# A change to a kernel

A Trainium2 kernel in raw Bass. Each change is traced through the code before it is run; then its result is given, and at the end why.

## The inputs

From the reference program:

~~~python
D_MODEL = 1024
BATCH = 1
SEQ = 128
DEPTH = 2
DEC_BATCH = 1
DEC_SEQ = 256
PAST_LEN = 128
GRID_W = 64
N_EVEN = (DEPTH + 1) // 2
N_ODD = DEPTH // 2
EPS = 1e-6
GN_EPS = 64e-5
ROPE_BASE = 10000.0
Q_BLOCK = 128
H_A = 4
DK_A = 64
DV_A = 128
ALPHA_RANK = 16
GATE_NORM = 16.0
CHUNK = 64
H_B = 8
N_B = 64
W_LORA = 64
A_LORA = 64
G_LORA = 128
H_C = 8
Q_RANK = 256
KV_RANK = 128
NOPE_C = 64
ROPE_C = 32
DV_C = 64
H_D = 4
DH_D = 64
DV_D = 128
N_EXPERTS = 16
N_GROUPS = 4
EXPERTS_PER_GROUP = N_EXPERTS // N_GROUPS
TOP_K = 2
D_FF_EXPERT = 512
MIX_WIDTH = H_A * DV_A + H_B * N_B
EVEN_SPLITS = (H_A * DK_A, H_A * DK_A, H_A * DV_A, H_A * DV_A, 2 * ALPHA_RANK,
               H_B * N_B, H_B * N_B, H_B * N_B, 2 * W_LORA, 2 * A_LORA, G_LORA)
ODD_SPLITS = (Q_RANK, KV_RANK, ROPE_C, H_D * 2 * DH_D, H_D * 2 * DH_D, H_D * DV_D)
EVEN_COLS = sum(EVEN_SPLITS)
ODD_COLS = sum(ODD_SPLITS)
kernel_name = 'hybrid_diffusion_prefix_trunk_step'
~~~

The reference program's inputs, by name, type and shape:

~~~text
x_prompt: float32 [1, 128, 1024]
x_sample: float32 [1, 256, 1024]
state_gla: float32 [1, 1, 2, 4, 64, 128]
state_rwkv: float32 [1, 1, 2, 8, 64, 64]
cache_mla_ckv: float32 [1, 1, 128, 128]
cache_mla_krope: float32 [1, 1, 128, 32]
cache_diff_k: float32 [1, 1, 4, 2, 128, 64]
cache_diff_v: float32 [1, 1, 4, 128, 128]
c: float32 [1, 1024]
c_ctx: float32 [1024]
norm_g: float32 [2, 2, 1024]
w_mod: float32 [2, 1024, 6144]
b_mod: float32 [2, 6144]
ev_w_in: float32 [1, 1024, 3488]
gla_a_up: float32 [1, 2, 16, 256]
gla_a_b: float32 [1, 2, 256]
gla_o_g: float32 [1, 128]
rw_w0: float32 [1, 2, 512]
rw_w2: float32 [1, 2, 64, 512]
rw_a0: float32 [1, 2, 512]
rw_a2: float32 [1, 2, 64, 512]
rw_g2: float32 [1, 128, 512]
rw_kk: float32 [1, 512]
rw_ka: float32 [1, 512]
rw_rk: float32 [1, 8, 64]
rw_gn_g: float32 [1, 512]
rw_gn_b: float32 [1, 512]
ev_w_out: float32 [1, 1024, 1024]
od_w_in: float32 [1, 1024, 1952]
mla_qa_g: float32 [1, 256]
mla_q_up: float32 [1, 256, 768]
mla_kva_g: float32 [1, 128]
mla_kv_up: float32 [1, 128, 1024]
mla_qn_g: float32 [1, 96]
mla_kn_g: float32 [1, 96]
diff_qn_g: float32 [1, 64]
diff_kn_g: float32 [1, 64]
diff_lam: float32 [1, 4, 64]
diff_subln_g: float32 [1, 128]
od_w_out: float32 [1, 1024, 1024]
moe_w_router: float32 [1024, 16]
moe_b_router: float32 [16]
moe_w_gate: float32 [2, 16, 1024, 512]
moe_w_up: float32 [2, 16, 1024, 512]
moe_w_down: float32 [2, 16, 512, 1024]
~~~

## The kernel

This version passes the check below. Parts that the changes do not touch are left out, as marked.

~~~python
import math
from contextlib import ExitStack
# ... lines 3 to 8 stand in the diff
P = 128
D = 1024
KD = D // P
TILES = 3
NTOK = TILES * P
# ... lines 14 to 16 left out
NE = 16
FF = 512
KF = FF // P
SLOTS = 3
CHUNK = KD * 512
EQ, EK_, EV, EG, EAL, ER, EKB, EVB, EWL, EAA, EGL, EVEN = 0, 256, 512, 1024, 1536, 1568, 2080, 2592, 3104, 3232, 3360, 3488
# ... lines 23 to 27 left out
_at = 0
for _n, _w in [("ident", 128), ("lt", 128), ("le", 128), ("gt", 128), ("ge", 128), ("half", 2),
               ("lvl0", 768), ("lvl1", 768), ("sel", 256), ("bdg", 256), ("bdr", 128), ("tie", 16),
               ("cosc", 64), ("sinc", 64), ("cosd", 128), ("sind", 128), ("one", 1)]:
# ... lines 32 to 37 stand in the diff
for _n, _w in [("gla_a_b", 512), ("rw_w0", 1024), ("rw_a0", 1024), ("rw_kk", 512), ("rw_ka", 512), ("rw_rk", 512)]:
    _R[_n] = (_at, _w)
    _at += _w
NROW_E = _at
_at = 0
for _n, _w in [("rw_gn_g", 512), ("rw_gn_b", 512), ("gla_o_g", 128)]:
# ... lines 44 to 46 left out
_at = 0
for _n, _w in [("mla_qa_g", 256), ("mla_kva_g", 128), ("mla_qn_g", 96), ("mla_kn_g", 96), ("diff_qn_g", 64),
               ("diff_kn_g", 64), ("diff_lam", 256), ("diff_subln_g", 128)]:
# ... lines 50 to 52 left out
def bc(ap, axis, n):
    a = ap.unsqueeze(axis)
    shape = list(a.shape)
    shape[axis] = n
    return a.broadcast_to(shape)
def build(nc, io, known):
    seen = {}
    count = {"pe": 0, "act": 0, "dve": 0, "pool": 0}
    with ExitStack() as ctx:
        def sb(name, cols, rows=P):
            return ctx.enter_context(nc.sbuf_tensor(name, [rows, cols], F32))
        sems = {}
        def sem(name):
            if name not in sems:
                sems[name] = ctx.enter_context(nc.semaphore(name))
            return sems[name]
        for e in count:
            sem(e)
        def tick(engine, *name):
            count[engine] += 1
            if name:
                seen[name] = (engine, count[engine])
            return sem(engine), 1
        def when(*name):
            engine, value = known.get(name, ("pe", 1)) if known is not None else ("pe", 1)
            if known and name not in known:
                raise KeyError(name)
            return sem(engine), value
        def end(engine, stage):
            seen[("end", engine, stage)] = (engine, count[engine])
        def meet(eng, me, stage, others=("pe", "act", "dve")):
            for e in others:
                if e != me:
                    s, value = when("end", e, stage)
                    if value > 0:
                        eng.wait_ge(s, value)
        PB = ctx.enter_context(nc.psum_tensor("PB", [P, 8, 512], F32))
# ... lines 90 to 93 left out
        ring = sb("ring", SLOTS * CHUNK)
        gate = sb("gate", 2 * 2 * D)
        modT = sb("modT", 96)
        mulA = sb("mulA", 2 * KD * 2)
        scT = sb("scT", 16)
# ... lines 99 to 105 stand in the diff
            s, w = _C[name]
            return cst[:, s + lo:s + (w if n is None else lo + n)]
        xv = x[:, :].rearrange("p (t d) -> p t d", t=TILES)
        hTv = hT[:, :].rearrange("p (k n) -> p k n", k=KD)
        slot = [ring[:, s * CHUNK:(s + 1) * CHUNK].rearrange("p (k n) -> p k n", k=KD) for s in range(SLOTS)]
        slot_dn = [ring[:, s * CHUNK:(s + 1) * CHUNK].rearrange("p (k n) -> p k n", k=KF) for s in range(SLOTS)]
        gatev = gate[:, :].rearrange("p (c s d) -> p c s d", c=2, s=2)
# ... lines 113 to 115 left out
        def carve(at):
            pos = [at]
            def take(words):
                a = pos[0]
                pos[0] += words
                assert pos[0] <= arena_words, pos[0]
                return arena[:, a:a + words]
            return take
        take = carve(0)
        E = take(2 * EVEN).rearrange("p (t n) -> p t n", t=2)
        rowsE = take(NROW_E)
        oG = take(2 * 512).rearrange("p (t n) -> p t n", t=2)
# ... lines 128 to 143 left out
        aup = take(512)
        w2 = take(512)
# ... lines 146 to 151 stand in the diff
        rowb = xn[0:2, :]
        take = carve(0)
# ... lines 154 to 169 left out
        qup = u0.rearrange("p (k n) -> p k n", k=2)
        prob = take(2 * 384).rearrange("p (b n) -> p b n", b=2)
# ... lines 172 to 181 stand in the diff
        stream = [("mod", (0, n), ("modp", 0, n)) for n in range(12)]
        stream += [("mix", MIX_EIN + n, ("ein", 0, n)) for n in range(7)]
        stream += [("mix", MIX_EIN + n, ("ein", 1, n)) for n in range(7)]
        stream += [("mix", MIX_EOUT + n, ("outp", 0, n)) for n in range(2)]
        first = len(stream)
# ... lines 187 to 212 stand in the diff
            owner = [None] * SLOTS
            def load(kind, src, name):
                s = where[name]
                if owner[s] is not None:
                    sp.wait_ge(*when(*owner[s]))
# ... lines 218 to 243 stand in the diff
        @block.gpsimd
        def _(pool):
            def dma(dst, src, name):
                pool.dma_start(dst, src).then_inc(sem(name), 16)
# ... lines 248 to 279 left out
            pool.wait_ge(sem("st_gla"), 8 * 16)
            pool.wait_ge(sem("st_rwkv"), 16 * 16)
# ... lines 282 to 284 left out
            for d in range(2):
                for h in range(4):
                    r = 64 * (h % 2)
                    dma(SG[r:r + 64, d, h // 2, 128 * (h % 2):128 * (h % 2) + 128], io["state_gla"][d, h], "ld_sg")
                for h in range(8):
# ... lines 290 to 295 stand in the diff
                    dma(gatev[:, c, s, :], io["b_gate"][1, s].partition_broadcast(P), "ld_bgate")
# ... lines 297 to 310 left out
            for h in range(4):
# ... lines 312 to 317 stand in the diff
            pool.wait_ge(sem("st_y"), TILES * 16)
        @block.tensor
        def _(pe):
            reader = [None] * 8
            def claim(b, *name):
                if reader[b] is not None:
                    pe.wait_ge(*when(*reader[b]))
                reader[b] = name
            def mm(out, lhsT, rhs, start=True, stop=True, **k):
                return nc.tensor.matmul(out, lhsT, rhs, start=start, stop=stop, **k)
            def tp(out, in_, n=P):
                return nc.tensor.transpose(out, in_, ident[0:n, 0:n])
            def chunk_landed(*name):
                pe.wait_ge(w_land[where[name]], landed[name])
                return slot[where[name]]
            def mods(l):
                def post(n):
                    pe.wait_ge(*when("modrow", l, n))
                    row = rowb[0:2, 512 * (n % 2):512 * (n % 2) + 512]
                    if n // 2 in (2, 5):
                        for c in range(2):
                            claim(2 + c, "gadd", l, n, c)
                            mm(PB[:, 2 + c, :], C("sel", 128 * c, 128)[0:2, :], row).then_inc(*tick("pe", "gb", l, n, c))
# ... lines 341 to 382 left out
            def gla(g, i, d):
# ... lines 384 to 387 left out
                mm(PB[:, 0, 0:256], loT[0:32, i, 3, :], aup[0:32, 256 * d:256 * d + 256]).then_inc(*tick("pe", "za", *u))
# ... lines 389 to 447 left out
            def rwkv_half(g, i, d, hf):
# ... lines 449 to 498 left out
                for n, c in enumerate((0, 1) if d == 0 else (1, 0)):
                    r = CH * c
                    if n:
                        pe.wait_ge(*when("S", *u, 0))
# ... lines 503 to 538 left out
            def states_T(name, src, wait):
                pe.wait_ge(*when(*wait)) if isinstance(wait, tuple) else pe.wait_ge(sem(wait), 16 * 16)
# ... lines 541 to 545 left out
            def even_out(g, i, t):
                pe.wait_ge(sem("ld_late"), 32 * (g + 1))
                claim(5, "omix", g, i)
                mm(PB[:, 5, :], loT[:, i, 2, :], g2w).then_inc(*tick("pe", "gm", g, i))
# ... lines 550 to 557 left out
            def router(l):
                pe.wait_ge(sem("ld_router"), 32)
# ... lines 560 to 563 left out
                for t in range(TILES):
                    for k in range(KD):
# ... lines 566 to 599 stand in the diff
                    claim(0, "cqT", t)
# ... lines 601 to 604 left out
                pe.wait_ge(sem("ld_odd"), 17 * 16)
                claim(1, "cqT", 3)
                tp(PB[:, 1, 0:128], cckv).then_inc(*tick("pe", "cT", 3))
# ... lines 608 to 641 left out
            def attend():
# ... lines 643 to 656 left out
                def scores(u):
                    q, kk, vs, n = operands(u)
                    claim(u % 2, "prob", u)
                    mm(PB[:, u % 2, 0:128 * n], q, kk).then_inc(*tick("pe", "sc", u))
# ... lines 661 to 738 left out
        def _(act):
            def step(ins, *name):
                ins.then_inc(*tick("act", *name))
                act.wait_ge(sem("act"), count["act"])
            def fn(out, in_, f, *name, **k):
                step(nc.scalar.activation(out, in_, f, **k), *name)
# ... lines 745 to 811 left out
            def even_out(g, i):
                act.wait_ge(*when("end", "dve", f"units{g}"))
# ... lines 814 to 827 stand in the diff
            for g, tiles in enumerate(((0,), (1, 2))):
# ... lines 829 to 843 left out
            for l in range(2):
                if l == 1:
# ... lines 846 to 861 left out
                    for u in range(48):
# ... lines 863 to 865 left out
                        if u >= 2:
                            act.wait_ge(*when("pT", u - 2))
                            act.wait_ge(*when("ov", u - 2))
# ... lines 869 to 873 left out
                end("act", f"mixer{l}")
# ... lines 875 to 881 stand in the diff
        def _(dve):
            V = nc.vector
            def step(ins, *name):
                ins.then_inc(*tick("dve", *name))
                dve.wait_ge(sem("dve"), count["dve"])
            def tt(out, a, b, op, *name):
                step(V.tensor_tensor(out, a, b, op), *name)
            def ts(out, a, s1, s2, op0, op1, *name):
                step(V.tensor_scalar(out, a, s1, s2, op0, op1) if op1 is not None else
                     V.tensor_scalar(out, a, s1, None, op0), *name)
            def stt(out, a, s, b, op0, op1, *name):
                step(V.scalar_tensor_tensor(out=out, in0=a, scalar=s, in1=b, op0=op0, op1=op1), *name)
            def cp(out, a, *name):
                step(V.tensor_copy(out, a), *name)
            def red(out, a, *name, op=ALU.add):
                step(V.tensor_reduce(out, a, AX.X, op), *name)
# ... lines 898 to 902 left out
            def mods(l):
                dve.wait_ge(sem("ld_bgate"), 16 * 4 * (l + 1))
                for n in range(12):
                    kind, half = n // 2, n % 2
# ... lines 907 to 943 left out
            def h8(ap, h=8):
                return ap.rearrange("p (h n) -> p h n", h=h)
# ... lines 946 to 1047 left out
            def even_out(g, i):
                dve.wait_ge(sem("ld_late"), 32 * (g + 1))
# ... lines 1050 to 1075 left out
            def residual(l):
                bank = 0
                for n in range(2):
                    for t in range(TILES):
# ... lines 1080 to 1082 left out
                        tt(tmp, PB[:, bank % 4, :], gv, ALU.mult, "outp", l, "evac", n, t)
                        xs = xv[:, t, 512 * n:512 * n + 512]
# ... lines 1085 to 1149 stand in the diff
                cos = bc(C("cos" + kind, w * (t - 1), w), 1, nh)
                sin = C("sin" + kind, w * (t - 1), w).rearrange("p (a b q) -> p a b q", a=2, b=2)
# ... lines 1152 to 1164 left out
            def odd_prepare():
                dve.wait_ge(sem("ld_odd"), 17 * 16)
# ... lines 1167 to 1238 left out
            def attend():
# ... lines 1240 to 1251 left out
                def out(u):
                    t, m = u // 16, u % 16
                    dve.wait_ge(*when("pv", u))
                    rec = small[:, 68:69]
# ... lines 1256 to 1266 left out
                for u in range(48):
# ... lines 1268 to 1272 left out
                    if u % 16 == 15:
# ... lines 1274 to 1276 left out
                        head_norm(od, h8(hd[:, 0:512], 4), 4, 128, R(rowsO, "diff_subln_g"), "dd", t)
                        ts(od, od, 1.0 - LAM_INIT, None, ALU.mult, None, "omix1", t)
# ... lines 1279 to 1286 stand in the diff
                if g == 1:
# ... lines 1288 to 1293 stand in the diff
                    step(V.memset(RH, 0.0))
                    step(V.memset(UU, 0.0))
                else:
                    dve.wait_ge(sem("ld_sg"), 8 * 16)
# ... lines 1298 to 1344 left out
def constants():
    import numpy as np
    a, b = np.arange(P)[:, None], np.arange(P)[None, :]
    same = (a // CH) == (b // CH)
    c = np.zeros((P, NCONST), np.float32)
    def put(name, v):
        s, w = _C[name]
        c[:, s:s + w] = v
    put("ident", a == b)
    put("lt", same & (a < b))
    put("le", same & (a <= b))
    put("gt", same & (a > b))
    put("ge", same & (a >= b))
    put("half", np.arange(P)[:, None] // CH == np.arange(2)[None, :])
    lv = np.concatenate([(a >> (v + 1) == b >> (v + 1)) & ((a >> v) % 2 == 0) & ((b >> v) % 2 == 1) for v in range(6)], 1)
    lv_t = np.concatenate([(a >> (v + 1) == b >> (v + 1)) & ((a >> v) % 2 == 1) & ((b >> v) % 2 == 0) for v in range(6)], 1)
    put("lvl0", lv)
    put("lvl1", lv_t)
    sel = np.zeros((P, 256))
    sel[0, 0:128] = 1
    sel[1, 128:256] = 1
    put("sel", sel)
    put("bdg", (a // 64) == (np.arange(256)[None, :] // 128))
# ... lines 1368 to 1373 stand in the diff
        tok = np.arange(256)
        ang_r = (tok // 64).astype(np.float32)[:, None] * inv
        ang_c = (tok % 64).astype(np.float32)[:, None] * inv
        ang = np.concatenate([ang_r, ang_r, ang_c, ang_c], -1).astype(np.float32)
        q = dim // 4
# ... lines 1379 to 1385 stand in the diff
        n = -(-w.shape[1] // 512) * 512
        w = np.concatenate([w, np.zeros((w.shape[0], n - w.shape[1]), w.dtype)], 1) if n != w.shape[1] else w
        return w.reshape(KD, P, n // 512, 512).transpose(2, 1, 0, 3).reshape(n // 512, P, CHUNK)
# ... lines 1389 to 1395 stand in the diff
    a["b_gate"] = np.stack([i["b_mod"][:, 2 * D:3 * D], i["b_mod"][:, 5 * D:6 * D]], 1)
# ... lines 1397 to 1423 left out
    io = {n: nc.dram_tensor(f"in_{n}", s, F32, kind="ExternalInput").ap() for n, s in shapes.items()}
    for n, s in _OUTS.items():
        io[n] = nc.dram_tensor(f"out_{n}", s, F32, kind="ExternalOutput").ap()
# ... lines 1427 to 1442 left out
~~~

## The check

Each version is built for the chip and then run in the instruction-level simulator with its race detector on. The run must end, and the outputs must be finite and agree with the reference within bounds. A version can fail by a data race, a semaphore race, a deadlock, NaN or inf, wrong values, a read of memory that it has not written, or a refusal by the build. The simulator fills memory that was never written with NaN and refuses most reads of bytes that still belong to an earlier tile.

## Change 1, to the kernel above

~~~diff
--- before.py
+++ after.py
@@ -3,6 +3,7 @@
 import concourse.bass as bass
 from concourse import mybir
 F32 = mybir.dt.float32
+I32 = mybir.dt.int32
 ALU = mybir.AluOpType
 ACT = mybir.ActivationFunctionType
 AX = mybir.AxisListType
@@ -32,6 +33,15 @@
     _C[_n] = (_at, _w)
     _at += _w
 NCONST = _at
+_M = {}
+_at = 0
+for _n, _w in [("earlier", 128), ("ones", 128), ("tri16", 256), ("row0", 16), ("extra", 80)]:
+    _M[_n] = (_at, _w)
+    _at += _w
+NMOE = _at
+CAP = P
+NX = (2 * NTOK - NE) // P
+ROWS = (NE + NX) * P
 COL_C, COL_NG, COL_BM, NCOL = 0, 16, 48, 144
 _R = {}
 _at = 0
@@ -99,7 +109,11 @@
         small = sb("small", 256)
         brout = sb("brout", 16)
         wrout = sb("wrout", KD * NE)
-        gates = sb("gates", TILES * NE)
+        gatek = sb("gatek", 2 * TILES)
+        rows_i = ctx.enter_context(nc.sbuf_tensor("rows_i", [P, 2 * TILES], I32))
+        xtab = ctx.enter_context(nc.sbuf_tensor("xtab", [P, 8], I32))
+        Xd = nc.dram_tensor("dispatched", (ROWS, D), F32, kind="Internal").ap()
+        Yd = nc.dram_tensor("expert_out", (ROWS, D), F32, kind="Internal").ap()
         arena_words = 26448
         arena = sb("arena", arena_words)
         def C(name, lo=0, n=None):
@@ -146,6 +160,7 @@
         a2 = take(512)
         rowsG = tokm.rearrange("p a n -> p (a n)")[:, 0:NROW_G]
         g2w = tokm[:, 3, :]
+        zeros = oG.rearrange("p t n -> p (t n)")
         tmpE = X4.rearrange("p h n -> p (h n)"), XT4.rearrange("p h n -> p (h n)"), T14.rearrange("p h n -> p (h n)")
         stg = G4
         xn = tokm.rearrange("p a n -> p (a n)")[:, 0:1024]
@@ -172,10 +187,24 @@
         probT = take(2 * 384).rearrange("p (b k n) -> p b k n", b=2, k=3)
         mix = u0[:, 0:1024]
         take = carve(0)
-        hid = take(2 * KF * NTOK).rearrange("p (b j n) -> p b j n", b=2, j=KF)
-        sil = take(4 * NTOK).rearrange("p (b n) -> p b n", b=4)
-        acc = take(TILES * D).rearrange("p (t d) -> p t d", t=TILES)
-        gcur = take(TILES)
+        slots_x = take(3 * CHUNK)
+        xb = take(2 * D).rearrange("p (b d) -> p b d", b=2)
+        xT = take(2 * D).rearrange("p (b n) -> p b n", b=2)
+        sil = take(2 * FF).rearrange("p (b n) -> p b n", b=2)
+        hid = take(2 * FF).rearrange("p (b n) -> p b n", b=2)
+        hidT = take(2 * FF).rearrange("p (b n) -> p b n", b=2)
+        yb = take(2 * D).rearrange("p (b d) -> p b d", b=2)
+        cmoe = take(NMOE)
+        route_w = take(1920)
+        mask = small[:, 176:224]
+        yg = slots_x[:, 0:6 * D].rearrange("p (c d) -> p c d", c=6)
+        assert 2 * D + 2 * FF == TILES * D
+        htok = arena[:, 3 * CHUNK + 2 * D:3 * CHUNK + 2 * D + TILES * D].rearrange("p (t d) -> p t d", t=TILES)
+        wslot = [[ring[:, m * CHUNK:(m + 1) * CHUNK] for m in range(3)],
+                 [slots_x[:, m * CHUNK:(m + 1) * CHUNK] for m in range(3)]]
+        def M(name):
+            a, w = _M[name]
+            return cmoe[:, a:a + w]
         def R(rows, name, lo=0, n=None):
             s, w = _R[name]
             return rows[:, s + lo:s + (w if n is None else lo + n)]
@@ -187,26 +216,42 @@
         stream += [("mod", (1, n), ("modp", 1, n)) for n in range(12)]
         stream += [("mix", MIX_OIN + n, ("oin", n)) for n in range(4)]
         stream += [("mix", MIX_OOUT + n, ("outp", 1, n)) for n in range(2)]
-        where, landed, before = {}, {}, []
-        cnt, pos = [0] * SLOTS, 0
+        where, landed = {}, {}
+        cnt = [0] * SLOTS
         for i, (kind, src, name) in enumerate(stream):
-            if i == first:
-                pos = 0
-                cnt = [c + NE for c in cnt]
-            s = pos % SLOTS
-            pos += 1
+            s = (i if i < first else i - first) % SLOTS
             cnt[s] += 1
             where[name], landed[name] = s, 16 * cnt[s]
-        base = [0, 0]
-        per = [sum(1 for n in stream[:first] if where[n[2]] == s) for s in range(SLOTS)]
-        per1 = [sum(1 for n in stream[first:] if where[n[2]] == s) for s in range(SLOTS)]
-        moe_base = [[16 * c for c in per], [16 * (a + NE + b) for a, b in zip(per, per1)]]
         w_land = [sem(f"w_landed{s}") for s in range(SLOTS)]
-        gu_done, silu_done, hid_done, dn_done, acc_done = (sem(n) for n in (
-            "gate_up_done", "silu_done", "hidden_done", "down_done", "acc_done"))
-        NJ = KF
-        ND = TILES * 2
-        CREDIT = 4
+        EARLY = 2
+        def steps(tag):
+            return {n: sem(f"{tag}_{n}") for n in (
+                "xT_p", "xT_a", "xT_v", "gu", "silu", "hid", "hT_p", "hT_v", "dn", "y_a", "y_v")}
+        def loop(S, base, stride, land, land_base, rows, stores):
+            return dict(S=S, base=base, k=stride, land=land, land_base=land_base, rows=rows, stores=stores)
+        def steps_of(L, step, i, c):
+            v = L["base"] + c + 1 + EARLY
+            return L["S"][step], (v if i is None else i * L["k"] + v)
+        def loads_of(L, sems, base, i, c):
+            v = base + 16 * (c // L["k"] + 1)
+            return sems, (v if i is None else i * 16 + v)
+        half = NE // 2
+        per = [sum(1 for n in stream[:first] if where[n[2]] == m) for m in range(SLOTS)]
+        per1 = [sum(1 for n in stream[first:] if where[n[2]] == m) for m in range(SLOTS)]
+        for n in stream[first:]:
+            landed[n[2]] += 16 * half
+        w_land1 = [sem(f"w_landed{m + 3}") for m in range(3)]
+        blk = steps("blk")
+        x_land = [sem(f"x_landed{b}") for b in range(2)]
+        y_st = [sem(f"y_stored{b}") for b in range(2)]
+        base_loop, extra_loop = [], []
+        for l in range(2):
+            ring_base = [16 * (per[m] + l * (half + per1[m])) for m in range(SLOTS)]
+            base_loop.append(loop(blk, l * NE, 2, [w_land, w_land1], [ring_base, [16 * half * l] * 3],
+                                  (x_land, 16 * half * l), (y_st, 16 * half * l + 16)))
+            ext = [sem(f"ext{l}_w_landed{m}") for m in range(3)]
+            extra_loop.append(loop(steps(f"ext{l}"), 0, 1, [ext], [[0] * 3],
+                                   ([sem(f"ext{l}_x_landed")], 0), ([sem(f"ext{l}_y_stored")], 16)))
         block = ctx.enter_context(nc.Block())
         @block.sync
         def _(sp):
@@ -218,26 +263,38 @@
                 owner[s] = name
                 dram = io["w_mod"][src[0], src[1]] if kind == "mod" else io["w_mix"][src]
                 sp.dma_start(ring[:, s * CHUNK:(s + 1) * CHUNK], dram).then_inc(w_land[s], 16)
-            def experts(layer):
-                for s in range(SLOTS):
-                    if owner[s] is not None:
-                        sp.wait_ge(*when(*owner[s]))
-                    owner[s] = None
-                with sp.Fori(0, NE) as i:
-                    sp.wait_ge(gu_done, i * NJ + layer * NE * NJ)
-                    for m in range(2):
-                        sp.dma_start(ring[:, m * CHUNK:(m + 1) * CHUNK],
-                                     io["w_moe"][layer][m][bass.ds(i, 1)].rearrange("e p n -> (e p) n"))\
-                            .then_inc(w_land[m], 16)
-                    sp.wait_ge(dn_done, i * ND + layer * NE * ND)
-                    sp.dma_start(ring[:, 2 * CHUNK:3 * CHUNK],
-                                 io["w_moe"][layer][2][bass.ds(i, 1)].rearrange("e p n -> (e p) n"))\
-                        .then_inc(w_land[2], 16)
+            def weights(L, l, i, c, b, e):
+                for m in range(3):
+                    sp.wait_ge(*steps_of(L, "gu" if m < 2 else "dn", i, c - L["k"]))
+                    sp.dma_start(wslot[b][m], io["w_moe"][l][m][bass.ds(e, 1)].rearrange("e p n -> (e p) n"))\
+                        .then_inc(L["land"][b][m], 16)
+            def experts(l):
+                L = base_loop[l]
+                for m in range(SLOTS):
+                    if owner[m] is not None:
+                        sp.wait_ge(*when(*owner[m]))
+                    owner[m] = None
+                weights(L, l, None, 0, 0, 0)
+                meet(sp, "sp", f"mixer{l}")
+                weights(L, l, None, 1, 1, 1)
+                with sp.Fori(1, half) as i:
+                    for b in range(2):
+                        weights(L, l, i, b, b, i * 2 + b)
+                sp.wait_ge(*when("rows", l))
+                n_extra = nc.sync.value_load(xtab[0:1, 7:8], min_val=0, max_val=NX)
+                with sp.If(n_extra > 0):
+                    X = extra_loop[l]
+                    sp.wait_ge(*steps_of(L, "gu", None, NE - 1))
+                    sp.wait_ge(*steps_of(L, "dn", None, NE - 1))
+                    with sp.Fori(0, NX) as i:
+                        e = nc.sync.value_load(xtab[0:1, bass.ds(i, 1)], min_val=0, max_val=NE - 1)
+                        weights(X, l, i, 0, 0, e)
+                        sp.wait_ge(*steps_of(X, "xT_p", i, -1))
+                        sp.dma_start(xb[:, 0, :], Xd[bass.ds(i * P + NE * P, P), :]).then_inc(X["rows"][0][0], 16)
+                sp.wait_ge(*when("y_all", l))
             for item in stream[:first]:
                 load(*item)
             experts(0)
-            sp.wait_ge(gu_done, NE * NJ)
-            sp.wait_ge(dn_done, NE * ND)
             for item in stream[first:]:
                 load(*item)
             experts(1)
@@ -290,6 +347,31 @@
                     r = 64 * (h % 2)
                     dma(stg[r:r + 64, d, (h // 2) * 128 + r:(h // 2) * 128 + r + 64], io["state_rwkv"][d, h], "ld_sr")
             late_rows(1)
+            def experts(l):
+                meet(pool, "pool", f"mixer{l}")
+                dma(cmoe, io["consts_moe"], "ld_cmoe")
+                pool.wait_ge(sem("xd_zero"), 32)
+                pool.wait_ge(*when("rows", l))
+                for t in range(TILES):
+                    pool.wait_ge(*when("htok", l, t))
+                    for ch in range(2):
+                        pool.indirect_dma_start(
+                            Xd, bass.IndirectOffsetOnAxis(ap=rows_i[:, 3 * ch + t:3 * ch + t + 1], axis=0),
+                            htok[:, t, :], None).then_inc(sem("dispatched"), 16)
+                pool.wait_ge(sem("dispatched"), 96 * (l + 1))
+                L = base_loop[l]
+                with pool.Fori(0, half) as i:
+                    for b in range(2):
+                        pool.wait_ge(*steps_of(L, "xT_p", i, b - 2))
+                        pool.dma_start(xb[:, b, :], Xd[bass.ds(i * 2 * P + b * P, P), :]).then_inc(x_land[b], 16)
+                pool.wait_ge(*when("y_all", l))
+                for t in range(TILES):
+                    for ch in range(2):
+                        pool.indirect_dma_start(
+                            yg[:, 3 * ch + t, :], None, Yd,
+                            bass.IndirectOffsetOnAxis(ap=rows_i[:, 3 * ch + t:3 * ch + t + 1], axis=0))\
+                            .then_inc(sem(f"combined{t}"), 16)
+            experts(0)
             meet(pool, "pool", "moe0")
             for c in range(2):
                 for s in range(2):
@@ -312,6 +394,7 @@
                 dma(io["new_dv"][h], O[:, 0, OVD + 128 * h:OVD + 128 * h + 128], "st_cache")
             pool.wait_ge(sem("st_cache"), 14 * 16)
             nc.gpsimd.memset(small[:, 255:256], 0.0).then_inc(*tick("pool", "caches_stored"))
+            experts(1)
             for t in range(TILES):
                 pool.wait_ge(*when("x_moe", 1, t))
                 dma(io["y"][t], xv[:, t, :], "st_y")
@@ -566,34 +649,90 @@
                         ins = mm(PB[:, 0, 16 * t:16 * t + 16], hTv[:, k, t * P:(t + 1) * P],
                                  wrout[:, 16 * k:16 * k + 16], k == 0, k == KD - 1)
                 ins.then_inc(*tick("pe", "rt", l))
+                for t in range(TILES):
+                    for b in range(2):
+                        claim(2 + (2 * t + b) % 4, "htok_c", l, t, b)
+                        for k in range(4):
+                            ins = tp(PB[:, 2 + (2 * t + b) % 4, 128 * k:128 * k + 128],
+                                     hTv[:, 4 * b + k, t * P:(t + 1) * P])
+                        ins.then_inc(*tick("pe", "htok_p", l, t, b))
+                pe.wait_ge(*when("mask", l))
+                claim(1, "place", l)
+                pe.wait_ge(sem("ld_cmoe"), 16 * (l + 1))
+                for t in range(TILES + 1):
+                    for q in range(t):
+                        ins = mm(PB[:, 1, 16 * t:16 * t + 16], M("ones"), mask[:, 16 * q:16 * q + 16], q == 0,
+                                 t == TILES and q == t - 1)
+                    if t < TILES:
+                        mm(PB[:, 1, 16 * t:16 * t + 16], M("earlier"), mask[:, 16 * t:16 * t + 16], t == 0, True)
+                ins.then_inc(*tick("pe", "places", l))
+            def rows_T(L, i, c, b):
+                pe.wait_ge(*loads_of(L, L["rows"][0][b], L["rows"][1], i, c))
+                pe.wait_ge(*steps_of(L, "xT_v", i, c - 1))
+                pe.wait_ge(*steps_of(L, "xT_a", i, c - 1))
+                pe.wait_ge(*steps_of(L, "hT_v", i, c - L["k"]))
+                for k in range(KD):
+                    ins = tp(PB[:, k // 4, 128 * (k % 4):128 * (k % 4) + 128], xb[:, b, 128 * k:128 * k + 128])
+                ins.then_inc(L["S"]["xT_p"], 1)
+            def gate_up(L, i, c, b):
+                pe.wait_ge(*steps_of(L, "xT_a", i, c))
+                pe.wait_ge(*steps_of(L, "xT_v", i, c))
+                pe.wait_ge(*steps_of(L, "silu", i, c - L["k"]))
+                pe.wait_ge(*steps_of(L, "hid", i, c - L["k"]))
+                for m in range(2):
+                    pe.wait_ge(*loads_of(L, L["land"][b][m], L["land_base"][b][m], i, c))
+                    w = wslot[b][m].rearrange("p (k n) -> p k n", k=KD)
+                    for k in range(KD):
+                        ins = mm(PB[:, 2 + 2 * m + b, :], xT[:, b, 128 * k:128 * k + 128], w[:, k, :], k == 0, k == KD - 1)
+                ins.then_inc(L["S"]["gu"], 1)
+            def hidden_T(L, i, c, b, ahead):
+                pe.wait_ge(*steps_of(L, "hid", i, c))
+                pe.wait_ge(*steps_of(L, "xT_a", i, c + ahead))
+                for k in range(KF):
+                    ins = tp(PB[:, 0, 128 * k:128 * k + 128], hid[:, b, 128 * k:128 * k + 128])
+                ins.then_inc(L["S"]["hT_p"], 1)
+            def down(L, i, c, b):
+                pe.wait_ge(*steps_of(L, "hT_v", i, c))
+                pe.wait_ge(*steps_of(L, "y_a", i, c - 1))
+                pe.wait_ge(*steps_of(L, "y_v", i, c - 1))
+                pe.wait_ge(*loads_of(L, L["land"][b][2], L["land_base"][b][2], i, c))
+                w = wslot[b][2].rearrange("p (k n) -> p k n", k=KF)
+                for h in range(2):
+                    for k in range(KF):
+                        ins = mm(PB[:, 6 + h, :], hidT[:, b, 128 * k:128 * k + 128], w[:, k, 512 * h:512 * h + 512],
+                                 k == 0, k == KF - 1)
+                ins.then_inc(L["S"]["dn"], 1)
             def experts(l):
                 for b in range(8):
                     if reader[b] is not None:
                         pe.wait_ge(*when(*reader[b]))
                     reader[b] = None
-                pe.wait_ge(*when("gates", l))
-                B = l * NE
-                with pe.Fori(0, NE) as i:
-                    pe.wait_ge(w_land[0], i * 16 + (moe_base[l][0] + 16))
-                    pe.wait_ge(w_land[1], i * 16 + (moe_base[l][1] + 16))
-                    for j in range(KF):
-                        pe.wait_ge(hid_done, i * NJ + (B * NJ + j + CREDIT - 1))
-                        for m in range(2):
-                            for k in range(KD):
-                                ins = mm(PB[:, 2 * m + j % 2, 0:NTOK], slot[m][:, k, 128 * j:128 * j + 128],
-                                         hTv[:, k, :], k == 0, k == KD - 1)
-                        ins.then_inc(gu_done, 1)
-                    pe.wait_ge(w_land[2], i * 16 + (moe_base[l][2] + 16))
-                    pe.wait_ge(hid_done, i * NJ + (B * NJ + NJ + CREDIT))
-                    for n in range(ND):
-                        t, c = n // 2, n % 2
-                        pe.wait_ge(acc_done, i * ND + (B * ND + n + 1))
-                        for j in range(KF):
-                            ins = mm(PB[:, 4 + n % 2, :], hid[:, 0, j, t * P:(t + 1) * P],
-                                     slot_dn[2][:, j, 512 * c:512 * c + 512], j == 0, j == KF - 1)
-                        ins.then_inc(dn_done, 1)
-                pe.wait_ge(acc_done, (B + NE) * ND + 2)
-                pe.wait_ge(hid_done, (B + NE) * NJ + CREDIT)
+                L = base_loop[l]
+                rows_T(L, None, 0, 0)
+                gate_up(L, None, 0, 0)
+                rows_T(L, None, 1, 1)
+                hidden_T(L, None, 0, 0, 1)
+                gate_up(L, None, 1, 1)
+                with pe.Fori(0, half - 1) as i:
+                    for n in (1, 2):
+                        rows_T(L, i, n + 1, (n + 1) % 2)
+                        down(L, i, n - 1, (n - 1) % 2)
+                        hidden_T(L, i, n, n % 2, 1)
+                        gate_up(L, i, n + 1, (n + 1) % 2)
+                down(L, None, NE - 2, 0)
+                hidden_T(L, None, NE - 1, 1, 0)
+                down(L, None, NE - 1, 1)
+                n_extra = nc.tensor.value_load(xtab[0:1, 7:8], min_val=0, max_val=NX)
+                with pe.If(n_extra > 0):
+                    X = extra_loop[l]
+                    for step in ("hT_v", "y_a", "y_v"):
+                        pe.wait_ge(*steps_of(L, step, None, NE - 1))
+                    with pe.Fori(0, NX) as i:
+                        rows_T(X, i, 0, 0)
+                        gate_up(X, i, 0, 0)
+                        hidden_T(X, i, 0, 0, 0)
+                        down(X, i, 0, 0)
+                pe.wait_ge(*when("y_all", l))
             def odd_keys_queries():
                 for t in range(TILES):
                     pe.wait_ge(*when("ocn", t))
@@ -814,14 +953,51 @@
                 fn(E[:, i, EG:EG + 512], E[:, i, EG:EG + 512], ACT.Silu, "siluG", g, i)
                 root("og", g, i)
                 root("oy", g, i)
+            def rows_copy(L, i, c, b):
+                act.wait_ge(*steps_of(L, "xT_p", i, c))
+                act.wait_ge(*steps_of(L, "gu", i, c - L["k"]))
+                nc.scalar.activation(xT[:, b, 0:512], PB[:, 0, :], ACT.Copy).then_inc(L["S"]["xT_a"], 1)
+            def silu(L, i, c, b):
+                act.wait_ge(*steps_of(L, "gu", i, c))
+                act.wait_ge(*steps_of(L, "hid", i, c - L["k"]))
+                nc.scalar.activation(sil[:, b, :], PB[:, 2 + b, :], ACT.Silu).then_inc(L["S"]["silu"], 1)
+            def store(L, i, c, b, row):
+                act.wait_ge(*steps_of(L, "dn", i, c))
+                act.wait_ge(*loads_of(L, L["stores"][0][b], L["stores"][1], i, c - L["k"]))
+                nc.scalar.activation(yb[:, b, 0:512], PB[:, 6, :], ACT.Copy).then_inc(L["S"]["y_a"], 1)
+                act.wait_ge(*steps_of(L, "y_a", i, c))
+                act.wait_ge(*steps_of(L, "y_v", i, c))
+                act.dma_start(Yd[row, :], yb[:, b, :]).then_inc(L["stores"][0][b], 16)
             def experts(l):
-                B = l * NE
-                with act.Fori(0, NE) as i:
-                    for j in range(KF):
-                        act.wait_ge(gu_done, i * NJ + (B * NJ + j + 1))
-                        act.wait_ge(hid_done, i * NJ + (B * NJ + j + CREDIT - 3))
-                        nc.scalar.activation(sil[:, j, :], PB[:, j % 2, 0:NTOK], ACT.Silu).then_inc(silu_done, 1)
+                L = base_loop[l]
+                rows_copy(L, None, 0, 0)
+                silu(L, None, 0, 0)
+                rows_copy(L, None, 1, 1)
+                silu(L, None, 1, 1)
+                with act.Fori(0, half - 1) as i:
+                    for n in (1, 2):
+                        rows_copy(L, i, n + 1, (n + 1) % 2)
+                        store(L, i, n - 1, (n - 1) % 2, bass.ds(i * 2 * P + (n - 1) * P, P))
+                        silu(L, i, n + 1, (n + 1) % 2)
+                for n in (NE - 2, NE - 1):
+                    store(L, None, n, n % 2, slice(n * P, (n + 1) * P))
+                n_extra = nc.scalar.value_load(xtab[0:1, 7:8], min_val=0, max_val=NX)
+                with act.If(n_extra > 0):
+                    X = extra_loop[l]
+                    for b in range(2):
+                        act.wait_ge(*loads_of(L, y_st[b], L["stores"][1], None, NE - 2 + b))
+                    with act.Fori(0, NX) as i:
+                        rows_copy(X, i, 0, 0)
+                        silu(X, i, 0, 0)
+                        store(X, i, 0, 0, bass.ds(i * P + NE * P, P))
+                    act.wait_ge(*loads_of(X, X["stores"][0][0], X["stores"][1], None, NX - 1))
+                for b in range(2):
+                    act.wait_ge(*loads_of(L, y_st[b], L["stores"][1], None, NE - 2 + b))
+                fn(small[:, 254:255], small[:, 75:76], ACT.Copy, "y_all", l)
             act.wait_ge(sem("ld_const"), 32)
+            act.wait_ge(*when("zeros"))
+            act.dma_start(Xd.rearrange("(b p) d -> p b d", p=P), bc(zeros, 1, NE + NX)).then_inc(sem("xd_zero"), 16)
+            act.dma_start(Yd[NE * P:ROWS, :].rearrange("(b p) d -> p b d", p=P), bc(zeros, 1, NX)).then_inc(sem("xd_zero"), 16)
             fn(scT[:, :], cols[:, COL_C:COL_C + 16], ACT.Silu, "scT")
             mods(0)
             norm(0, 0)
@@ -875,7 +1051,13 @@
                 norm(l, 1)
                 act.wait_ge(*when("rt", l))
                 fn(small[:, 128:176], PB[:, 0, 0:48], ACT.Sigmoid, "scores", l)
-                act.wait_ge(*when("gates", l))
+                for t in range(TILES):
+                    for b in range(2):
+                        act.wait_ge(*when("htok_p", l, t, b))
+                        fn(htok[:, t, 512 * b:512 * b + 512], PB[:, 2 + (2 * t + b) % 4, :], ACT.Copy,
+                           "htok_c", l, t, b)
+                    seen[("htok", l, t)] = ("act", count["act"])
+                act.wait_ge(*when("rows", l))
                 experts(l)
                 end("act", f"moe{l}")
         @block.vector
@@ -1085,65 +1267,125 @@
                         tt(xs, xs, tmp, ALU.add)
                         bank += 1
             def route(l):
+                at = [0]
+                def w(n):
+                    at[0] += n
+                    return route_w[:, at[0] - n:at[0]]
+                sel, c2, gsc, grank, big = w(48), w(192), w(12), w(48), w(768)
+                rank, f0, f1, gw, row, ge = w(48), w(48), w(48), w(48), w(48), w(48)
+                cum, xbk, off, ov, rec = w(16), w(16), w(16), w(16), w(4)
+                c1 = big[:, 0:192]
+                v4 = lambda a: a.rearrange("p (g e) -> p g e", e=4)
+                v44 = lambda a: a.rearrange("p (g e j) -> p g e j", e=4, j=4)
+                v16 = lambda a: a.rearrange("p (t e) -> p t e", e=16)
+                s = small[:, 128:176]
+                tie = bc(C("tie").rearrange("p (e j) -> p e j", e=4), 1, 12)
                 dve.wait_ge(sem("ld_router"), 32)
                 dve.wait_ge(*when("scores", l))
-                s, sel, rank, keep = (arena[:, 64 * n:64 * n + 16] for n in range(4))
-                gsc, grank = arena[:, 256:260], arena[:, 264:268]
-                c1, c2 = arena[:, 320:384], arena[:, 384:448]
-                tie = C("tie")
-                tie44 = tie.rearrange("p (e j) -> p e j", e=4)
+                tt(v16(sel), v16(s), bc(brout[:, :], 1, TILES), ALU.add)
+                tt(v44(c1), bc(v4(sel), 2, 4), bc(v4(sel), 3, 4), ALU.is_gt)
+                tt(v44(c2), bc(v4(sel), 2, 4), bc(v4(sel), 3, 4), ALU.is_equal)
+                tt(v44(c2), v44(c2), tie, ALU.mult)
+                tt(c1, c1, c2, ALU.add)
+                red(rank, c1.rearrange("p (g j) -> p g j", j=4))
+                ts(mask, rank, 1.5, None, ALU.is_lt, None)
+                tt(sel, sel, mask, ALU.mult)
+                red(gsc, v4(sel))
+                tt(v44(c1[:, 0:48]), bc(v4(gsc), 2, 4), bc(v4(gsc), 3, 4), ALU.is_gt)
+                tt(v44(c2[:, 0:48]), bc(v4(gsc), 2, 4), bc(v4(gsc), 3, 4), ALU.is_equal)
+                tt(v44(c2[:, 0:48]), v44(c2[:, 0:48]), tie[:, 0:TILES], ALU.mult)
+                tt(c1[:, 0:48], c1[:, 0:48], c2[:, 0:48], ALU.add)
+                red(grank[:, 0:12], c1[:, 0:48].rearrange("p (g j) -> p g j", j=4))
+                ts(grank[:, 0:12], grank[:, 0:12], 0.5, None, ALU.is_lt, None)
+                tt(v4(mask), v4(mask), bc(grank[:, 0:12], 2, 4), ALU.mult, "mask", l)
+                tt(gw, mask, s, ALU.mult)
+                red(rec[:, 0:TILES], v16(gw))
+                step(V.reciprocal(rec[:, 0:TILES], rec[:, 0:TILES]))
+                tt(v16(gw), v16(gw), bc(rec[:, 0:TILES], 2, 16), ALU.mult)
+                dve.wait_ge(sem("ld_cmoe"), 16 * (l + 1))
+                tri = M("tri16").rearrange("p (e j) -> p e j", e=16)
+                tt(big.rearrange("p (t e j) -> p t e j", t=TILES, e=16), bc(v16(mask), 2, 16), bc(tri, 1, TILES), ALU.mult)
+                red(rank, big.rearrange("p (g j) -> p g j", j=16))
+                ts(f0, rank, 0.5, None, ALU.is_lt, None)
+                tt(f0, f0, mask, ALU.mult)
+                tt(f1, mask, f0, ALU.subtract)
+                dve.wait_ge(*when("places", l))
+                cp(cum, PB[:, 1, 48:64])
+                ts(xbk, cum, CAP + 0.5, None, ALU.is_ge, None)
+                ts(ov, cum, 2 * CAP + 0.5, None, ALU.is_ge, None)
+                tt(xbk, xbk, ov, ALU.add)
+                tt(big[:, 0:256].rearrange("p (e j) -> p e j", e=16), bc(xbk, 1, 16), tri, ALU.mult)
+                red(off, big[:, 0:256].rearrange("p (e j) -> p e j", e=16))
+                tt(cum, off, xbk, ALU.add)
+                ts(ov, off, float(CAP), float((NE - 1) * P), ALU.mult, ALU.add)
+                tt(ov, ov, M("row0"), ALU.subtract)
+                ts(ge, PB[:, 1, 0:48], CAP - 0.5, None, ALU.is_ge, None)
+                tt(v16(row), PB[:, 1, 0:48].rearrange("p (t e) -> p t e", e=16), bc(M("row0"), 1, TILES), ALU.add,
+                   "place", l)
+                tt(v16(ge), v16(ge), bc(ov, 1, TILES), ALU.mult)
+                tt(row, row, ge, ALU.add)
+                for ch, f in enumerate((f0, f1)):
+                    tt(c2[:, 0:48], f, gw, ALU.mult)
+                    red(gatek[:, 3 * ch:3 * ch + 3], v16(c2[:, 0:48]))
+                    tt(f, f, row, ALU.mult)
+                    red(rec[:, 0:3], v16(f))
+                    cp(rows_i[:, 3 * ch:3 * ch + 3], rec[:, 0:3])
+                tt(big[:, 0:80].rearrange("p (b e) -> p b e", e=16), bc(cum, 1, NX),
+                   M("extra").rearrange("p (b e) -> p b e", e=16), ALU.is_le)
+                red(off[:, 0:NX], big[:, 0:80].rearrange("p (b e) -> p b e", e=16))
+                ts(off[:, 0:NX], off[:, 0:NX], float(NE - 1), None, ALU.min, None)
+                cp(off[:, 7:8], cum[:, 15:16])
+                step(V.memset(off[:, NX:7], 0.0))
+                cp(xtab[:, :], off[:, 0:8], "rows", l)
+            def rows_copy(L, i, c, b):
+                dve.wait_ge(*steps_of(L, "xT_p", i, c))
+                dve.wait_ge(*steps_of(L, "gu", i, c - L["k"]))
+                V.tensor_copy(xT[:, b, 512:1024], PB[:, 1, :]).then_inc(L["S"]["xT_v"], 1)
+            def hidden(L, i, c, b):
+                dve.wait_ge(*steps_of(L, "silu", i, c))
+                dve.wait_ge(*steps_of(L, "hT_p", i, c - L["k"]))
+                V.tensor_tensor(hid[:, b, :], sil[:, b, :], PB[:, 4 + b, :], ALU.mult).then_inc(L["S"]["hid"], 1)
+            def hidden_copy(L, i, c, b):
+                dve.wait_ge(*steps_of(L, "hT_p", i, c))
+                dve.wait_ge(*steps_of(L, "dn", i, c - L["k"]))
+                V.tensor_copy(hidT[:, b, :], PB[:, 0, :]).then_inc(L["S"]["hT_v"], 1)
+            def out_copy(L, i, c, b):
+                dve.wait_ge(*steps_of(L, "dn", i, c))
+                dve.wait_ge(*loads_of(L, L["stores"][0][b], L["stores"][1], i, c - L["k"]))
+                V.tensor_copy(yb[:, b, 512:1024], PB[:, 7, :]).then_inc(L["S"]["y_v"], 1)
+            def experts(l):
+                L = base_loop[l]
+                rows_copy(L, None, 0, 0)
+                hidden(L, None, 0, 0)
+                rows_copy(L, None, 1, 1)
+                hidden_copy(L, None, 0, 0)
+                hidden(L, None, 1, 1)
+                with dve.Fori(0, half - 1) as i:
+                    for n in (1, 2):
+                        rows_copy(L, i, n + 1, (n + 1) % 2)
+                        out_copy(L, i, n - 1, (n - 1) % 2)
+                        hidden_copy(L, i, n, n % 2)
+                        hidden(L, i, n + 1, (n + 1) % 2)
+                out_copy(L, None, NE - 2, 0)
+                hidden_copy(L, None, NE - 1, 1)
+                out_copy(L, None, NE - 1, 1)
+                n_extra = nc.vector.value_load(xtab[0:1, 7:8], min_val=0, max_val=NX)
+                with dve.If(n_extra > 0):
+                    X = extra_loop[l]
+                    for b in range(2):
+                        dve.wait_ge(*loads_of(L, y_st[b], L["stores"][1], None, NE - 2 + b))
+                    with dve.Fori(0, NX) as i:
+                        rows_copy(X, i, 0, 0)
+                        hidden(X, i, 0, 0)
+                        hidden_copy(X, i, 0, 0)
+                        out_copy(X, i, 0, 0)
                 for t in range(TILES):
-                    s = small[:, 128 + 16 * t:144 + 16 * t]
-                    tt(sel, s, brout[:, :], ALU.add)
-                    for gi in range(4):
-                        a = sel[:, 4 * gi:4 * gi + 4]
-                        o1 = c1[:, 16 * gi:16 * gi + 16].rearrange("p (e j) -> p e j", e=4)
-                        o2 = c2[:, 16 * gi:16 * gi + 16].rearrange("p (e j) -> p e j", e=4)
-                        tt(o1, bc(a, 1, 4), bc(a, 2, 4), ALU.is_gt)
-                        tt(o2, bc(a, 1, 4), bc(a, 2, 4), ALU.is_equal)
-                        tt(o2, o2, tie44, ALU.mult)
-                        tt(o1, o1, o2, ALU.add)
-                    red(rank, c1.rearrange("p (e j) -> p e j", j=4))
-                    ts(keep, rank, 1.5, None, ALU.is_lt, None)
-                    tt(c1[:, 0:16], sel, keep, ALU.mult)
-                    red(gsc, c1[:, 0:16].rearrange("p (g e) -> p g e", g=4))
-                    o1 = c1[:, 0:16].rearrange("p (e j) -> p e j", e=4)
-                    o2 = c2[:, 0:16].rearrange("p (e j) -> p e j", e=4)
-                    tt(o1, bc(gsc, 1, 4), bc(gsc, 2, 4), ALU.is_gt)
-                    tt(o2, bc(gsc, 1, 4), bc(gsc, 2, 4), ALU.is_equal)
-                    tt(o2, o2, tie44, ALU.mult)
-                    tt(o1, o1, o2, ALU.add)
-                    red(grank, o1)
-                    ts(grank, grank, 0.5, None, ALU.is_lt, None)
-                    tt(h8(keep, 4), h8(keep, 4), bc(grank, 2, 4), ALU.mult)
-                    tt(keep, keep, s, ALU.mult)
-                    red(small[:, 0:1], keep)
-                    step(V.reciprocal(small[:, 0:1], small[:, 0:1]))
-                    ts(gates[:, 16 * t:16 * t + 16], keep, small[:, 0:1], None, ALU.mult, None)
-                step(V.memset(acc, 0.0))
-                cp(small[:, 2:3], small[:, 0:1], "gates", l)
-            def experts(l):
-                B = l * NE
-                with dve.Fori(0, NE) as i:
-                    V.tensor_copy(gcur, gates[:, bass.ds(i, TILES, step=NE)]).then_inc(sem("gcur"), 1)
-                    for j in range(KF):
-                        dve.wait_ge(silu_done, i * NJ + (B * NJ + j + 1))
-                        if j == 0:
-                            dve.wait_ge(dn_done, i * ND + B * ND)
-                        V.tensor_tensor(hid[:, 0, j, :], sil[:, j, :], PB[:, 2 + j % 2, 0:NTOK], ALU.mult)\
-                            .then_inc(hid_done, 1)
-                    dve.wait_ge(sem("gcur"), i + (B + 1))
-                    for n in range(ND):
-                        t, c = n // 2, n % 2
-                        dve.wait_ge(dn_done, i * ND + (B * ND + n + 1))
-                        a = acc[:, t, 512 * c:512 * c + 512]
-                        V.scalar_tensor_tensor(out=a, in0=PB[:, 4 + n % 2, :], scalar=gcur[:, t:t + 1], in1=a,
-                                               op0=ALU.mult, op1=ALU.add).then_inc(acc_done, 1)
-                    dve.wait_ge(acc_done, i * ND + (B * ND + ND + 2))
-                dve.wait_ge(acc_done, (B + NE) * ND + 2)
-                for t in range(TILES):
-                    tt(acc[:, t, :], acc[:, t, :], gatev[:, 0 if t == 0 else 1, 1, :], ALU.mult)
-                    tt(xv[:, t, :], xv[:, t, :], acc[:, t, :], ALU.add, "x_moe", l, t)
+                    dve.wait_ge(sem(f"combined{t}"), 32 * (l + 1))
+                    y0, y1 = yg[:, t, :], yg[:, 3 + t, :]
+                    ts(y0, y0, gatek[:, t:t + 1], None, ALU.mult, None)
+                    stt(y0, y1, gatek[:, 3 + t:4 + t], y0, ALU.mult, ALU.add)
+                    tt(y0, y0, gatev[:, 0 if t == 0 else 1, 1, :], ALU.mult)
+                    tt(xv[:, t, :], xv[:, t, :], y0, ALU.add, "x_moe", l, t)
             def rope(v, t, kind, nh, tmp):
                 w = 32 if kind == "c" else 64
                 q = w // 4
@@ -1279,8 +1521,12 @@
                         mixed(1, t)
             dve.wait_ge(sem("ld_const"), 32)
             dve.wait_ge(sem("ld_x"), 16 * TILES)
-            V.memset(small[:, 70:71], 0.0).then_inc(hid_done, CREDIT)
-            V.memset(small[:, 71:72], 0.0).then_inc(acc_done, 2)
+            step(V.memset(zeros, 0.0), "zeros")
+            step(V.memset(small[:, 70:80], 0.0))
+            ahead = [(S[name], EARLY) for S in [blk] + [X["S"] for X in extra_loop] for name in S]
+            ahead += [(n, 16) for n in y_st + [X["stores"][0][0] for X in extra_loop]]
+            for n, (which, value) in enumerate(ahead):
+                V.memset(small[:, 80 + n:81 + n], 0.0).then_inc(which, value)
             mods(0)
             norm(0, 0)
             for g, tiles in enumerate(((0,), (1, 2))):
@@ -1288,6 +1534,7 @@
                     pass
                 copies(("ein", g), tiles, 7, EVEN, E)
                 if g == 0:
+                    dve.wait_ge(sem("xd_zero"), 32)
                     dve.wait_ge(sem("ld_even"), 16 * 5)
                     dve.wait_ge(*when("SG0"))
                     dve.wait_ge(*when("SR0"))
@@ -1368,6 +1615,11 @@
     put("bdr", (a // 64) == (b // 64))
     put("tie", np.tile((np.arange(4)[None, :] < np.arange(4)[:, None]).reshape(1, 16), (P, 1)))
     put("one", 1.0)
+    m = np.zeros((P, NMOE), np.float32)
+    for name, v in (("earlier", a < b), ("ones", 1.0), ("row0", np.arange(NE) * P), ("extra", np.arange(80) // 16),
+                    ("tri16", (np.arange(16)[None, :] < np.arange(16)[:, None]).reshape(1, 256))):
+        s, w = _M[name]
+        m[:, s:s + w] = v
     for kind, dim in (("c", 32), ("d", 64)):
         half = dim // 2
         inv = (1.0 / (np.float32(10000.0) ** (np.arange(0, half, 2, dtype=np.float32) / np.float32(half)))).astype(np.float32)
@@ -1379,7 +1631,7 @@
         sign = np.concatenate([-np.ones(q), np.ones(q), -np.ones(q), np.ones(q)])
         put("cos" + kind, np.cos(ang).reshape(2, P, dim).transpose(1, 0, 2).reshape(P, 2 * dim))
         put("sin" + kind, (np.sin(ang) * sign).reshape(2, P, dim).transpose(1, 0, 2).reshape(P, 2 * dim))
-    return c
+    return c, m
 def layout(i):
     import numpy as np
     def blocks(w):
@@ -1389,7 +1641,7 @@
     def column(v):
         return v.reshape(-1, P).T
     a = {}
-    a["consts"] = constants()
+    a["consts"], a["consts_moe"] = constants()
     a["x"] = np.concatenate([i["x_prompt"].reshape(1, P, D), i["x_sample"].reshape(2, P, D)], 0)
     cc = np.stack([column(i["c_ctx"]), column(i["c"][0])], 2).reshape(P, 16)
     a["cols"] = np.concatenate([cc, column(i["norm_g"].reshape(-1)), column(i["b_mod"].reshape(-1))], 1)
~~~

### Trace

1. Hunks in order.
   - Header: adds I32, the `_M` table (608 columns), CAP=128, NX=(768-16)//128=5 and ROWS=21*128=2688.
   - Buffers: `gates` becomes `gatek`, `rows_i`, `xtab`, and DRAM `Xd`, `Yd`. `zeros` aliases `oG`. The MoE carve is new.
   - Semaphores: two weight sets, eleven step semaphores per loop with credit EARLY=2, `x_land`, `y_st`, and `ext*` sets.
   - SP: weight prefetch and a conditional extra loop.
   - Pool: loads `cmoe`, scatters, loads rows, gathers.
   - PE: token transposes in banks 2-5, counts in bank 1, then rows_T, gate_up, hidden_T and down.
   - ACT: copies, silu, stores to `Yd`, zero fill.
   - DVE: vectorised route, copies, combine, credits.
   - Constants: `consts_moe`.

2. Does the carve fit? slots_x 12288, xb to 14336, xT 16384, sil 17408, hid 18432, hidT 19456, yb 21504, cmoe 22112, route_w 24032. This is below 26448. route uses 48+192+12+48+768+288+64+4=1424 of 1920. `htok` spans 14336..17408, exactly xT and sil.

3. Can xT or sil overwrite `htok` while the scatter reads it? Pool waits `sem("dispatched"), 96 * (l + 1)` before any row load. xT is copied after `xT_p`, which follows `x_land`. This closes.

4. Routing numbers. `earlier` gives out[b,e] = count of a<b, and `ones` adds the earlier tiles. In bank 1, t=0 starts and stops; t=1 restarts at q=0 and accumulates; t=3 yields totals. The Trainium skill's PSUM page says a first matmul clears only bits over the bank, not data, and each earlier column group is finished by then. For position 128 with off=0, row = 128 + 15*128 = 2048 = block 16. For position 127, row = e*128+127. Extra blocks per expert are 0, 1 or 2 (total at most 384); their sum is at most 5. `extra` gives block b its expert as the count of cum[e] <= b, clipped to 15. Rows are unique, so the scatter has no repeated index. Both counting chains are exact in fp32, and `cp` to int32 receives whole numbers.

5. Is `cum` or `off` reused too early? `ov` is formed from `off` before `red(off[:, 0:NX], ...)`, and `xbk` is read before `cum` is replaced. Columns 5 and 6 of `off` are memset and column 7 is copied. Every op goes through `step`, which waits on itself.

6. Base-loop values for layer 0, base 0. rows_T(0) waits `xT_v` at 2, `hT_v` at 1: credits meet both. Pool's load of chunk 2i+b waits `xT_p` at 2i+b+1, which is credit 2 plus chunk 2i+b-2 completed. SP's chunk 2 waits `gu` at 3, after chunk 0. In the last PE trip, i=6, rows_T reaches chunk 15, down 13 and hidden_T 14; the tail does 14, 15, 15. `y_st` ends at 16+128=144, and ACT waits for 16+16*(14//2+1)=144. Layer 1 has base 16, and the layer-0 counts end at 18 = 16+2, so the sequence continues.

7. Do the engine orders close a cycle? PE: rows_T(n+1), down(n-1), hidden_T(n), gate_up(n+1). ACT: copy(n+1), store(n-1), silu(n+1). DVE: copy(n+1), out(n-1), hidden_copy(n), hidden(n+1). At n=1, copy(2) needs rows_T(2), which needs hT_v(0), issued before hidden(1). down(0) needs hT_v(0); store(0) needs dn(0) and y_v(0); hidden_T(1) needs hid(1) and xT_a(2), both earlier. SP's third weight for chunk 3 waits dn(1), which follows gate_up(2) and rows_T(3) on PE and waits hT_v(1), y_a(0) and y_v(0). No cycle.

8. Bank sharing. Bank 0 serves rows_T and hidden_T: rows_T(n+1) waits hT_v(n-1), and hidden_T(n) waits xT_a(n+1). Banks 2+b and 4+b wait silu and hid two chunks back. Banks 6 and 7 wait y_a and y_v of the previous chunk. ACT and DVE read different banks.

9. Weight counts. Ring slots receive per[m], then 8, then per1[m], then 8. ring_base for l=1 adds half+per1, and `landed[n[2]] += 16 * half` matches. Only one load is outstanding per slot semaphore, since SP waits on the consumer first, so the skill's warning about two DMAs sharing a count does not bite. `dispatched` and `combined{t}` are waited only at full totals.

10. The extra loop: k=1, base 0. gate_up waits silu at i+2, and SP waits xT_p at i+2. Stores start at 16 and end at 96, as ACT waits. Chunk 14's leftovers are covered: SP waits gu and dn of 15, PE waits hT_v, y_a, y_v of 15, and ACT and DVE wait both `y_st`. All five trips run on one branch value, read by all four engines after `rows` (PE reaches it through `x_land`).

11. DRAM contents. `Xd` is zeroed whole, and `Yd` for blocks 16..20; base stores fill 0..15. Gathers follow `y_all`, which waits every store. `yg` lies in slots_x, whose last reader is down(15). `oG` is not reused before `dve.wait_ge(sem("xd_zero"), 32)`.

12. Credits: 33+4=37 memsets use `small` columns 80..116, and 75 is written before ACT reads it. Could a credit mix with a real increment? Real ones follow many DVE ticks issued after the memsets. Whether norm's scratch uses those columns at that moment is in left-out lines.

13. Early writes into the arena: slot 1 weights (0..12288) and `cmoe` (21504..22112) start after `meet(..., f"mixer{l}")`, while norm(l,1) still runs with `xn` in tokm. E, rowsE and oG occupy 0..12096 first (6976+4096+1024), so tokm begins at 12096 or later. Its exact place is left out, as is the wait on `caches_stored` that protects `O` against SP in layer 1. Nothing printed shows an overlap.

14. Operands: `tensor_tensor` patterns reach three free dims, PSUM inputs are one per op, GpSimd touches no PSUM, and the transposing work is on PE. Every new name has a writer before its first read.

15. Forecast: the printed synchronisation closes. The riskiest access is the prefetch into slots_x, guarded by `meet(sp, "sp", f"mixer{l}")`; the remaining doubt is a race there or on `cmoe`, in lines left out.

Verdict before the run: it passes the check (chance of passing: 68 in 100).

### Result

The version failed with a data race.

~~~text
RaceCondition: Single-core race (core 0)
WRITE(arena) without proper synchronization with prior op READ(arena) that updates st_cache to 16, but this WRITE only waited on st_cache >= 0. Both are SDMA packets (numbered per (queue, engine) ring, over the whole run, in the order their producers registered them): prior is packets on SWDGE queue 0 (qPoolDynamic) engines 0,1,2,3,4,5,6,7,8,9,10,11,12,13,14,15 (#118 on engine 0); current is packets on HWDGE queue of SP (qSPDynamicHW) engines 0,1,2,3,4,5,6,7,8,9,10,11,12,13,14,15 (#97 on engine 0): different DMA queues, and nothing but a waited semaphore orders packets across queues. Remedy: w [cut]
Prior Instruction I-547 :  PL DMACopy wait:S[dve]>=1032 out=[dt.float32@out_new_ckv_set:[[128, 128], [1, 128]]] in=[dt.float32@arena_set+256:[[26448, 128], [1, 128]]] queue=qPoolDynamic mode=Copy oob_is_err=True cce_op=AluOpType.bypass single_packet=False ant_dge_precooked=False  update:S[st_cache]+=16
Current Instruction I-261 :  SP DMACopy wait:S[blk_gu]>=18 out=[dt.float32@arena_set:[[26448, 128], [1, 4096]]] in=[dt.float32@in_w_moe10_set+524288:[[4096, 128], [1, 4096]]] queue=qSPDynamicHW mode=Copy oob_is_err=True cce_op=AluOpType.bypass single_packet=False ant_dge_precooked=True  update:S[w_landed3]+=16
~~~

## Trying a fix

The write is SP's `weights(L, l, None, 1, 1, 1)` in layer 1: source offset 524288 is expert 1 of matrix 0, and `w_landed3` is `w_land1[0]`. It fills arena words 0..4095. Its `blk_gu` wait is 16 - 1 + 1 + 2 = 18, already met by layer 0. The prior read is Pool's `new_ckv` store, words 256..383. `meet(sp, "sp", f"mixer{l}")` covers PE, ACT and DVE, not the DMAs that Pool issued. The new prefetch into `slots_x` therefore starts with `st_cache` unawaited. Only the message's remedy is cut. Pool waits `st_cache` at 14 * 16 and then ticks `caches_stored`, so SP must wait for that tick in layer 1. Here it covers all three loads, and the ring prefetch stays early. Pool's `cmoe` load already follows that wait; `O` likely ends below `htok`.

~~~diff
--- before.py
+++ after.py
@@ -277,4 +277,6 @@
                 weights(L, l, None, 0, 0, 0)
                 meet(sp, "sp", f"mixer{l}")
+                if l == 1:
+                    sp.wait_ge(*when("caches_stored"))
                 weights(L, l, None, 1, 1, 1)
                 with sp.Fori(1, half) as i:
~~~

All 14 cache stores finish before `caches_stored` ticks, so the three slot 1 loads of layer 1 follow every read of `O`. Pool reaches that tick before its own `experts(1)`, and SP has by then issued every mixer weight, so no cycle should arise. No count changes. What remains is a second fault further on in layer 1 or in the extra loop, for instance an `htok` write against a cache source placed in left-out lines. Chance of passing: 77 in 100.

The patched version passed the check.

The run confirms that SP's unordered write was the fault, and no second fault showed; the patched version was not run on a chip. The patch cures it. It gives up the overlap of layer 1's slot 1 loads with all 14 cache stores, while the ring's expert 0 loads stay early. "`O` likely ends below `htok`" is a guess at left-out lines.

## Why change 1 failed

The deciding rule is in the message and in the Trainium skill's DMA page: a waited completion semaphore orders one DMA against another on a different queue, and here nothing else does. A chip could therefore store weights as cache output. How often it would is not run. Before the change SP's DMAs wrote only to `ring`, so SP never touched bytes that Pool was storing.

The trace in hindsight. Step 13 went wrong. It wrote of "the wait on `caches_stored` that protects `O` against SP in layer 1" as though such a wait stood in left-out lines. SP's `experts` is printed whole in the change, and no wait on `st_cache` or on `caches_stored` comes before `weights(L, l, None, 1, 1, 1)`. The printed `dma(io["new_dv"][h], O[:, 0, OVD + 128 * h:OVD + 128 * h + 128], "st_cache")` showed that Pool reads `O` by DMA. The printed `meet` defaults to `others=("pe", "act", "dve")`, and the end marks of those engines do not show that such a store has finished.

Step 8 also erred in "ACT and DVE read different banks": ACT's `rows_copy` and DVE's `hidden_copy` both read `PB[:, 0, :]`. They are kept apart because `hidden_T` waits for `xT_a` of chunk `c + ahead` and `rows_T` waits for `hT_v`, so no collision follows from the slip.

Step 15 named the right access but repeated the error of step 13: "the printed synchronisation closes" is false. The patched version keeps `meet` and adds the missing wait after it. The recounted values of steps 6, 10 and 12 hold.

To carry over. When a change lets a DMA prefetch into memory that another queue's stores still read, check that the issuing engine waits until those stores have completed, on their semaphore or on a tick that follows such a wait, and list which engines a barrier helper really covers.
